# A change to a kernel

A Trainium2 kernel in raw Bass. Each change is traced through the code before it is run; then its result is given, and at the end why.

## The inputs

From the reference program:

~~~python
D_MODEL = 1024
BATCH = 1
SEQ = 2048
DEPTH = 2
GRID_W = 64
CTX_LEN = 256
N_EVEN = (DEPTH + 1) // 2
N_ODD = DEPTH // 2
EPS = 1e-6
GLA_HEADS = 4
GLA_DK = 64
GLA_DV = 128
GLA_GATE_RANK = 16
GLA_TAU = 16.0
GLA_CHUNK = 64
MLA_HEADS = 4
MLA_Q_RANK = 256
MLA_KV_RANK = 128
MLA_NOPE = 128
MLA_ROPE = 64
MLA_V = 128
ROPE_BASE = 10000.0
Q_BLOCK = 128
FOURIER_GROUPS = 4
FOURIER_GW = D_MODEL // FOURIER_GROUPS
D_FF = 2816
N_EXPERTS = 8
TOP_K = 2
D_FF_EXPERT = 3584
IN_SPLITS = (GLA_HEADS * GLA_DK, GLA_HEADS * GLA_DK, GLA_HEADS * GLA_DV, GLA_GATE_RANK, GLA_GATE_RANK,
             GLA_HEADS * GLA_DV, MLA_Q_RANK, MLA_KV_RANK, MLA_ROPE)
D_IN = (2 * GLA_HEADS * GLA_DK + 2 * GLA_HEADS * GLA_DV + 2 * GLA_GATE_RANK
        + MLA_Q_RANK + MLA_KV_RANK + MLA_ROPE)
MIX_WIDTH = GLA_HEADS * GLA_DV + MLA_HEADS * MLA_V
kernel_name = "hybrid_gla_mla_fnet_moe_dit"
~~~

The reference program's inputs, by name, type and shape:

~~~text
x: float32 [1, 2048, 1024]
c: float32 [1, 1024]
ctx: float32 [1, 256, 1024]
c_ctx: float32 [1024]
w_mod: float32 [2, 1024, 6144]
b_mod: float32 [2, 6144]
g_mix_pre: float32 [2, 1024]
g_mix_post: float32 [2, 1024]
g_ffn_pre: float32 [2, 1024]
g_ffn_post: float32 [2, 1024]
e_w_in: float32 [1, 1024, 2016]
e_w_gate_f: float32 [1, 16, 256]
e_b_gate_f: float32 [1, 256]
e_w_gate_b: float32 [1, 16, 256]
e_b_gate_b: float32 [1, 256]
e_gla_norm: float32 [1, 128]
e_q_norm: float32 [1, 256]
e_w_uq: float32 [1, 256, 768]
e_kv_norm: float32 [1, 128]
e_w_ukv: float32 [1, 128, 1024]
e_w_o: float32 [1, 1024, 1024]
e_w1: float32 [1, 1024, 2816]
e_w3: float32 [1, 1024, 2816]
e_w2: float32 [1, 2816, 1024]
o_w_o: float32 [1, 1024, 1024]
o_w_router: float32 [1, 1024, 8]
o_w1: float32 [1, 8, 1024, 3584]
o_w3: float32 [1, 8, 1024, 3584]
o_w2: float32 [1, 8, 3584, 1024]
~~~

## The kernel

This version passes the check below. Parts that the changes do not touch are left out, as marked.

~~~python
from contextlib import ExitStack
import numpy as np
import concourse.bass as bass
from concourse import mybir
F32 = mybir.dt.float32
U32 = mybir.dt.uint32
I32 = mybir.dt.int32
ALU = mybir.AluOpType
ACT = mybir.ActivationFunctionType
AXX = mybir.AxisListType.X
P = 128
BANK = 512
D = 1024
KD = D // P
SEQ = 2048
# ... lines 16 to 18 left out
NA = NT + NC
EPS = 1e-6
HEADS = 4
DK, DV = 64, 128
RANK = 16
QR, KVR, ROPE, NOPE = 256, 128, 64, 128
# ... lines 25 to 41 left out
    def sbuf(self, name, shape, dt=F32):
        return self.ctx.enter_context(self.nc.sbuf_tensor(f"{self.name}_{name}", shape, dt))
    def psum(self, name, shape, dt=F32):
        return self.ctx.enter_context(self.nc.psum_tensor(f"{self.name}_{name}", shape, dt))
    def sem(self, name):
        handle = self.ctx.enter_context(self.nc.semaphore(f"{self.name}_{name}"))
        self.numbers.append(handle.num)
        return handle
# ... lines 50 to 53 left out
def enter(nc, cc, w_mod, b_mod, g_mix_pre, g_ffn_pre, g_mix_post, g_ffn_post, src, w, dst, ident_d, cols_d, gate_d):
    NB = 4
    blocks = [(b * BANK, min(D_IN, (b + 1) * BANK)) for b in range(NB)]
    WIDE = 4 * BANK
# ... lines 58 to 64 left out
    with ExitStack() as ctx:
        m = Memory(nc, ctx, "en")
        W = m.sbuf("w", [P, KD, D_IN])
# ... lines 68 to 72 left out
        ACC = m.sbuf("acc", [P, 2, WIDE])
        onesP = m.sbuf("onesP", [P, 32])
        B = m.sbuf("b", [1, 2, WIDE])
# ... lines 76 to 102 left out
        ht_a, ht_v, banks_done, banks_a, banks_v = (m.sem(n) for n in ("ht_a", "ht_v", "banks_done", "banks_a", "banks_v"))
# ... lines 104 to 110 left out
        def _(sp):
            def chunk(c):
# ... lines 113 to 118 left out
                if k == 0:
                    if grp >= 2:
                        sp.wait_ge(row_done, grp - 1)
                    sp.dma_start(B[:, grp % 2], bm[l][:, q * WIDE:(q + 1) * WIDE]).then_inc(b_in[grp % 2], 16)
# ... lines 123 to 170 left out
        def _(pe):
# ... lines 172 to 210 left out
            def transposes(n):
                pe.wait_ge(xn_done, n + 1)
                if n:
                    pe.wait_ge(ht_a, n)
                    pe.wait_ge(ht_v, n)
# ... lines 216 to 218 left out
            def bank(n, b):
                a, z = blocks[b] if n >= NC else NEEDED[b]
                if n:
                    pe.wait_ge(banks_v if b % 2 else banks_a, 2 * (n - 1) + b // 2 + 1)
                for k in range(KD):
                    last = nc.tensor.matmul(psO[:, b, 0:z - a], HT[:, n % 2, k], W[:, k, a:z], start=k == 0, stop=k == KD - 1)
                last.then_inc(banks_done, 1)
# ... lines 226 to 229 left out
            for n in range(NA):
                pe.wait_ge(ht_a, n + 1)
                pe.wait_ge(ht_v, n + 1)
# ... lines 233 to 244 left out
        def _(act):
# ... lines 246 to 255 left out
            def front(n):
# ... lines 257 to 263 left out
                last.then_inc(ht_a, 1)
            def bank(n, b):
                a, z = blocks[b] if n >= NC else NEEDED[b]
                if n == 0 and b == 0:
                    act.wait_ge(o_cleared, 1)
                act.wait_ge(banks_done, NB * n + b + 1)
                if n >= 2 and b == 0:
                    act.wait_ge(o_stored[n % 2], 16 * (n // 2))
                nc.scalar.activation(O[:, n % 2, a:z], psO[:, b, 0:z - a], ACT.Copy).then_inc(banks_a, 1)
# ... lines 273 to 293 left out
        def _(dve):
# ... lines 295 to 333 left out
            def front(n):
# ... lines 335 to 341 left out
                last.then_inc(ht_v, 1)
            def weigh(c):
                grp, k = c // KD, c % KD
                dve.wait_ge(c_in[c % RING], 16 * (c // RING + 1))
                if k == 0:
                    dve.wait_ge(sil_done, 1)
                    dve.wait_ge(row_done, max(1, grp - 1))
                    last = nc.vector.tensor_scalar(ACC[:, grp % 2], CH[:, c % RING], SIL[:, k, 0:1], None, ALU.mult)
                else:
                    dve.wait_ge(chunk_added, c - KD)
                    last = nc.vector.scalar_tensor_tensor(ACC[:, grp % 2], CH[:, c % RING], SIL[:, k, 0:1], ACC[:, grp % 2], ALU.mult, ALU.add)
                last.then_inc(chunk_added, 1)
            def bank(n, b):
                a, z = blocks[b] if n >= NC else NEEDED[b]
                if n == 0 and b == 1:
                    dve.wait_ge(o_cleared, 1)
                dve.wait_ge(banks_done, NB * n + b + 1)
                if n >= 2 and b == 1:
                    dve.wait_ge(o_stored[n % 2], 16 * (n // 2))
                nc.vector.tensor_copy(O[:, n % 2, a:z], psO[:, b, 0:z - a]).then_inc(banks_v, 1)
# ... lines 362 to 377 left out
def dense(nc, mix_d, w_o, x0_d, gate0, cols, w1, w3, w2, gate1, x1_d, x2_d, ident_d, HX, clear):
    F = w1.shape[2]
    FW = 2 * P
    FC = F // FW
    NB = SEQ // BANK
    TB = BANK // P
    HB = BANK // 2
    HK = KD // 2
# ... lines 386 to 392 stand in the diff
    U2, U3, U4, C22, C12, C21 = range(1, 7)
    with ExitStack() as ctx:
        m = Memory(nc, ctx, "de")
        BIG = m.sbuf("big", [P, NT, D])
        TX = m.sbuf("tx", [P, 3, HK * HB])
        WR = m.sbuf("wr", [P, WRING, KD, FW])
# ... lines 399 to 404 stand in the diff
        eps = m.sbuf("eps", [P, 1])
        PS = m.psum("ps", [P, 8, BANK])
        YA = HX
        WO = BIG[:, 0:KD]
        MIX = [BIG[:, 8 + s] for s in range(2)]
# ... lines 410 to 418 stand in the diff
        XT = [HX[:, TB * p:TB * (p + 1)].rearrange("p t n -> p (t n)").rearrange("p (k n) -> p k n", k=KD) for p in range(NB)]
        n_clear = clear[0].shape[0] // P
# ... lines 421 to 428 left out
        sq_x0, root_x0, inv_x0, normed0, xt_done, ht_a, ht_v = (
            m.sem(n) for n in ("sq_x0", "root_x0", "inv_x0", "normed0", "xt_done", "ht_a", "ht_v"))
        w_in = [m.sem(f"w_in{s}") for s in range(WRING)]
# ... lines 432 to 437 stand in the diff
        sq_x, root_x, inv_x, normed = (m.sem(n) for n in ("sq_x", "root_x", "inv_x", "normed"))
        block = ctx.enter_context(nc.Block())
# ... lines 440 to 443 left out
        def rx(t):
            return BIG[:, 12 + t % RING] if t < NT - 1 else TX[:, 0]
        def settled_beside(n, lag):
            i = n % FC - 1 - lag
# ... lines 448 to 453 stand in the diff
        def _(sp):
            def load_mix(n):
# ... lines 456 to 466 left out
            def load_w(u):
                if u >= 2 * N:
                    return
                if u >= WRING:
                    sp.wait_ge(prod_done, PROD * (u - WRING + 1))
                sp.dma_start(WR[:, u % WRING], (w1v, w3v)[u % 2][u // 2 % FC]).then_inc(w_in[u % WRING], 16)
            def load_w2(n):
# ... lines 474 to 480 stand in the diff
                    sp.wait_ge(prod_done, PROD * 2 * N)
                elif t >= RING:
# ... lines 483 to 513 left out
            for n in range(N):
# ... lines 515 to 521 left out
                t = settled_beside(n, 1)
                if t is not None:
                    store_x2(t)
                t = settled_beside(n, 3)
                if t is not None and t + RING < NT - 1:
# ... lines 527 to 530 left out
            for t in range(NT - TB, NT):
# ... lines 532 to 535 left out
        def _(pe):
            pe.wait_ge(ident_in, 16)
            def turn_mix(n):
# ... lines 539 to 542 left out
                for k in range(KD):
                    last = nc.tensor.transpose(PS[:, k // 4, k % 4 * P:(k % 4 + 1) * P], MIX[n % 2][:, k * P:(k + 1) * P], ident[:, :])
                last.then_inc(mt_done, 1)
            def project_mix(n):
# ... lines 547 to 550 left out
                for h in range(2):
                    if n == 0:
                        pe.wait_ge(wo_in[h], 16)
                    for k in range(KD):
                        last = nc.tensor.matmul(PS[:, o_bank(n) + h], HM[n % 2][:, k], WO[:, k, h * BANK:(h + 1) * BANK],
                                                start=k == 0, stop=k == KD - 1)
                last.then_inc(o_done, 1)
            def turn_x(n):
# ... lines 559 to 561 left out
                elif n:
                    pe.wait_ge(ht_a, n)
                    pe.wait_ge(ht_v, n)
                for k in range(KD):
                    last = nc.tensor.transpose(PS[:, turn_bank(n) + k // 4, k % 4 * P:(k % 4 + 1) * P], XN[n % 2][:, k * P:(k + 1) * P], ident[:, :])
                last.then_inc(xt_done, 1)
            def up(u):
                n, w, s, p = u // 2, u % 2, u % WRING, u // 2 // FC
                def product(at, left, right, start=True):
                    for k in range(HK):
                        last = nc.tensor.matmul(PS[:, at, 0:HB], left[:, k], right[:, k], start=start and k == 0, stop=k == HK - 1, skip_group_check=not start)
                    last.then_inc(prod_done, 1)
                pe.wait_ge(w_in[s], 16 * (u // WRING + 1))
                if u % (2 * FC) == 0:
                    pe.wait_ge(ht_a, min(TB * (p + 1), NT))
                    pe.wait_ge(ht_v, min(TB * (p + 1), NT))
                if u:
                    pe.wait_ge(comb, COMB * (u - 1) + C22)
# ... lines 580 to 592 stand in the diff
                pe.wait_ge(q_done, u + 1)
                product(u % 2, quarter(s, 0, 1), tokens(p, 1, 0), start=False)
                if w:
# ... lines 596 to 623 stand in the diff
                    turn_mix(n + 1)
                project_mix(n)
                if n:
                    turn_x(n - 1)
            up(0)
            turn_x(NT - 1)
# ... lines 630 to 637 stand in the diff
            act.wait_ge(eps_set, 1)
            def take_mix(n):
                act.wait_ge(mt_done, n + 1)
                if n >= 2:
                    act.wait_ge(o_done, n - 1)
                nc.scalar.activation(HM[n % 2][:, 4:8], PS[:, 1].rearrange("p (k n) -> p k n", k=4), ACT.Copy).then_inc(hm_a, 1)
            def norm_o(n):
# ... lines 645 to 647 left out
                nc.scalar.activation(XN[n % 2].rearrange("p (h n) -> p h n", h=2), PS[:, o_bank(n):o_bank(n) + 2], ACT.Square,
# ... lines 649 to 656 left out
            def modulate(n):
                act.wait_ge(xt_done, n + 1)
                act.wait_ge(const_in, 32)
                for k in range(4, 8):
                    last = nc.scalar.activation(XT[n // TB][:, k, n % TB * P:(n % TB + 1) * P], PS[:, turn_bank(n) + 1, (k - 4) * P:(k - 3) * P],
                                                ACT.Identity, bias=mod[:, 0, k:k + 1], scale=mod[:, 1, k:k + 1])
                last.then_inc(ht_a, 1)
            def keep(u):
                n, w = u // 2, u % 2
                act.wait_ge(prod_done, PROD * u + P1)
                if w == 0 and n:
                    act.wait_ge(a_done, MULT * (n - 1) + 1)
                if w == 1 and n:
                    act.wait_ge(comb, COMB * (u - 2) + U2)
                nc.scalar.activation(TMP[:, w, 0], PS[:, u % 2, 0:HB], ACT.Copy).then_inc(q_done, 1)
            def silu(u):
                act.wait_ge(prod_done, PROD * u + P2)
                act.wait_ge(comb, COMB * u + U2)
                nc.scalar.activation(TMP[:, 0, 0], PS[:, u % 2, 0:HB], ACT.Silu).then_inc(s_done, 1)
                for q, made in ((3, C22), (1, C12), (2, C21)):
# ... lines 677 to 683 stand in the diff
                nc.scalar.activation(junk, YA[:, t], ACT.Square, accum_out=stat[:, 1, 0, t:t + 1]).then_inc(sq_y, 1)
                act.wait_ge(sq_y, t + 1)
                nc.scalar.activation(stat[:, 1, 1, t:t + 1], stat[:, 1, 0, t:t + 1], ACT.Sqrt, bias=eps[:, 0:1], scale=1.0 / D).then_inc(root_y, 1)
            def norm_x(t):
                act.wait_ge(summed, t + 1)
                nc.scalar.activation(junk, rx(t), ACT.Square, accum_out=stat[:, 1, 3, t:t + 1]).then_inc(sq_x, 1)
                act.wait_ge(sq_x, t + 1)
                nc.scalar.activation(stat[:, 1, 4, t:t + 1], stat[:, 1, 3, t:t + 1], ACT.Sqrt, bias=eps[:, 0:1], scale=1.0 / D).then_inc(root_x, 1)
# ... lines 692 to 701 left out
            for n in range(N):
                if n:
                    keep(2 * n)
# ... lines 705 to 717 stand in the diff
                    norm_y(t + 1)
                norm_x(t)
        @block.vector
        def _(dve):
            nc.vector.memset(eps[:, :], EPS).then_inc(eps_set, 1)
            def take_mix(n):
# ... lines 724 to 726 left out
                nc.vector.tensor_copy(HM[n % 2][:, 0:4], PS[:, 0].rearrange("p (k n) -> p k n", k=4)).then_inc(hm_v, 1)
            def add_x0(n):
# ... lines 729 to 732 left out
                nc.vector.scalar_tensor_tensor(XN[n % 2].rearrange("p (h n) -> p h n", h=2), PS[:, o_bank(n):o_bank(n) + 2],
# ... lines 734 to 743 left out
            def modulate(n):
                dve.wait_ge(xt_done, n + 1)
                for k in range(4):
# ... lines 747 to 784 stand in the diff
                nc.vector.tensor_tensor(T[:, 3], PS[:, 1 - u % 2, 0:HB], T[:, 2], ALU.add).then_inc(comb, 1)
# ... lines 786 to 791 stand in the diff
                if w:
                    made(C12)
                    hidden(3, 0, 1, 1, T[:, 1])
                product(P4)
                nc.vector.tensor_tensor(T[:, 2], T[:, 2], PS[:, 3, 0:HB], ALU.subtract).then_inc(comb, 1)
# ... lines 797 to 814 stand in the diff
                dve.wait_ge(inv_y, t + 1)
                nc.vector.scalar_tensor_tensor(YA[:, t], YA[:, t], stat[:, 1, 2, t:t + 1], G[:, :], ALU.mult, ALU.mult).then_inc(scaled, 1)
                dve.wait_ge(scaled, t + 1)
                dve.wait_ge(x1_in[t % RING], 16 * (t // RING + 1))
                nc.vector.tensor_tensor(rx(t), rx(t), YA[:, t], ALU.add).then_inc(summed, 1)
            def norm_x(t):
                dve.wait_ge(root_x, t + 1)
                nc.vector.reciprocal(stat[:, 1, 5, t:t + 1], stat[:, 1, 4, t:t + 1]).then_inc(inv_x, 1)
                dve.wait_ge(inv_x, t + 1)
                nc.vector.tensor_scalar(YA[:, t], rx(t), stat[:, 1, 5, t:t + 1], None, ALU.mult).then_inc(normed, 1)
            take_mix(0)
            for n in range(NT):
                if n + 1 < NT:
                    take_mix(n + 1)
                add_x0(n)
# ... lines 830 to 844 stand in the diff
                if t is not None:
                    add_x(t)
# ... lines 847 to 854 stand in the diff
                if t + 1 < NT:
                    add_x(t + 1)
                norm_x(t)
            dve.wait_ge(normed, NT)
        @block.gpsimd
        def _(pool):
            pool.memset(ZERO[:, :], 0.0).then_inc(zero_set, 1)
            pool.wait_ge(zero_set, 1)
            def weight_sums(u):
                w, s = u % 2, u % WRING
                pool.wait_ge(w_in[s], 16 * (u // WRING + 1))
                if u >= 2:
                    pool.wait_ge(prod_done, PROD * (u - 1))
                else:
                    pool.wait_ge((mt_done, o_done)[u], NT)
                A11, A12, A21, A22 = (quarter(s, i, j) for i in range(2) for j in range(2))
                nc.gpsimd.tensor_tensor(SM[w][:, 0], A11, A21, ALU.subtract).then_inc(w_sums, 1)
                pool.wait_ge(w_sums, SUMS * u + S3)
                nc.gpsimd.tensor_tensor(A21, A21, A22, ALU.add).then_inc(w_sums, 1)
                pool.wait_ge(w_sums, SUMS * u + S1)
# ... lines 875 to 883 stand in the diff
def mla_prepare(nc, proj_d, q_norm, kv_norm, rope_tok, ident_d, ckvT, krT, ckv, cqT):
    W = D_IN - COL_CQ
    KV, KR = COL_CKV - COL_CQ, COL_KR - COL_CQ
    RING = 4
    with ExitStack() as ctx:
# ... lines 889 to 891 left out
        N = m.sbuf("n", [P, 2, QR])
# ... lines 893 to 948 left out
        def _(dve):
            nc.vector.memset(eps[:, :], EPS).then_inc(eps_set, 1)
            dve.wait_ge(const_in, 48)
            def normalise(n):
# ... lines 953 to 967 left out
                nc.vector.tensor_scalar(N[:, s], x[:, 0:QR], stat[:, n, 4:5], None, ALU.mult)
# ... lines 969 to 993 left out
def mla_attend(nc, w_uqT, w_uq_rope, w_ukT, w_ukv, rope_feat, ident_d, ckvT, krT, ckv, cqT, mix_d, w2_d, wt_d):
# ... lines 995 to 1005 left out
    HB = BANK // 2
    FC = w2_d.shape[1] // (2 * P)
    PIECES = NE * FC * 2
    PER_T = PIECES // NT
    with ExitStack() as ctx:
# ... lines 1011 to 1022 left out
        MX = m.sbuf("mx", [P, HEADS * DV])
# ... lines 1024 to 1026 left out
        BR = m.sbuf("br", [P, RING, 2, 2, HB])
# ... lines 1028 to 1057 left out
        def _(sp):
# ... lines 1059 to 1079 left out
            for t in range(NT):
# ... lines 1081 to 1086 left out
                sp.dma_start(rows(mix_d[:, HEADS * DV:2 * HEADS * DV], t), MX[:, :]).then_inc(m_out, 16)
# ... lines 1088 to 1091 left out
        def _(pool):
            for i in range(PIECES):
                s = i % RING
                B11, B12, B21, B22 = (BR[:, s, h, c] for h in range(2) for c in range(2))
# ... lines 1096 to 1098 left out
                nc.gpsimd.tensor_tensor(BT[:, s, 0], B12, B11, ALU.subtract).then_inc(bt_made, 1)
                nc.gpsimd.tensor_tensor(BT[:, s, 2], B22, B12, ALU.subtract).then_inc(bt_made, 1)
                pool.wait_ge(bt_made, 4 * i + 1)
                nc.gpsimd.tensor_tensor(BT[:, s, 1], B22, BT[:, s, 0], ALU.subtract).then_inc(bt_made, 1)
                pool.wait_ge(bt_made, 4 * i + 3)
                nc.gpsimd.tensor_tensor(BT[:, s, 3], BT[:, s, 1], B21, ALU.subtract).then_inc(bt_made, 1)
# ... lines 1105 to 1273 left out
def gla(nc, proj_d, w_gate, b_gate, cum_d, rest_d, mask_d, ident_d, g, mix_d):
    C = P // 2
    QK = HEADS * DK
    W = HEADS * DV
# ... lines 1278 to 1287 left out
    with ExitStack() as ctx:
# ... lines 1289 to 1303 left out
        S = m.sbuf("s", [P, 2 * NA, HEADS, DV])
# ... lines 1305 to 1330 left out
        rooted, inverted, gained, mixed, stored = (m.sem(n) for n in ("rooted", "inverted", "gained", "mixed", "stored"))
# ... lines 1332 to 1338 left out
        def _(sp):
# ... lines 1340 to 1362 left out
            for i, t in enumerate(backward):
                if i == 0:
                    sp.wait_ge(d_done, NA)
                if i >= NR:
                    sp.wait_ge(mixed, i - NR + 1)
                    sp.dma_start(rows(mix_d[:, 0:W], backward[i - NR] - NC), O[:, backward[i - NR] - NC]).then_inc(stored, 16)
                sp.dma_start(R[:, i % NR], rows(proj_d[:, COL_R:COL_CQ], t)).then_inc(r_in[i % NR], 16)
            for i in range(NT - NR, NT):
                sp.wait_ge(mixed, i + 1)
# ... lines 1372 to 1483 left out
        def _(act):
# ... lines 1485 to 1502 left out
            def take(t):
# ... lines 1504 to 1506 left out
                nc.scalar.activation(S[C:P, b:b + 2].rearrange("p c h v -> p c (h v)"), psS[C:P, :], ACT.Copy).then_inc(ds_out, 1)
# ... lines 1508 to 1534 left out
        def _(dve):
# ... lines 1536 to 1538 left out
            def gates(t):
# ... lines 1540 to 1548 left out
                nc.vector.scalar_tensor_tensor(LA[:, grp % 2, j], NEG[:, j], 2.0, psU[:, :], ALU.mult, ALU.subtract).then_inc(u_out, 1)
# ... lines 1550 to 1610 left out
            def add(i):
                ps, o = psS if i % 2 else psT, O[:, backward[i] - NC]
                dve.wait_ge(outer_done, i + 1)
                nc.vector.tensor_tensor(o, o, ps[:, 0], ALU.add).then_inc(summed, 1)
# ... lines 1615 to 1665 left out
def fourier(nc, HX, tw1_d, tw2_d, dft_d, alt_d, wa_d, wb_d, x_d, order_d, gate, cols_mix, cols, w_router, iota_d, tri_d, ones_d, rows_d, level_d, x_out, xs_d,
# ... lines 1667 to 1675 left out
    with ExitStack() as ctx:
# ... lines 1677 to 1707 left out
        TMP = m.sbuf("tmp", [P, 2, 2, NE])
# ... lines 1709 to 1722 left out
        H = [HX[:, 4 * j:4 * j + 4] for j in range(4)]
# ... lines 1724 to 1735 left out
        a_done, at_out, al_out = m.sem("a_done"), m.sem("at_out"), m.sem("al_out")
# ... lines 1737 to 1739 left out
        sq_x, root_x, inv_x, normed, tr_done, ht_a, ht_v = (m.sem(n) for n in ("sq_x", "root_x", "inv_x", "normed", "tr_done", "ht_a", "ht_v"))
# ... lines 1741 to 1809 left out
            def bank():
                n = count[0]
                count[0] += 1
                return n
# ... lines 1814 to 2240 left out
NE = 8
UNIT = 32
HALVES = (128, 144, 176, 224)
NS = len(HALVES)
LIST = 32
JOBS = LIST - 1
# ... lines 2247 to 2265 left out
def finish(nc, ys_d, POS, GK, x_d, order_d, gate, out):
    DEPTH = 6
    with ExitStack() as ctx:
# ... lines 2269 to 2280 left out
        first, mixed, squared, rooted, inverted, scaled, summed = (
# ... lines 2282 to 2325 left out
        def _(dve):
            nc.vector.memset(eps[:, :], EPS).then_inc(eps_set, 1)
            dve.wait_ge(const_in, 16)
            def mix(t):
                s = t % DEPTH
                dve.wait_ge(first, t + 1)
                nc.vector.scalar_tensor_tensor(Y[:, s, 1], Y[:, s, 1], GK[:, 1, t:t + 1], Y[:, s, 0], ALU.mult, ALU.add).then_inc(mixed, 1)
# ... lines 2333 to 2344 left out
def experts(nc, xs_d, cols, ident_d, w1, w3, w2, wt, CT, GG, GK, ys_d):
    F = w1.shape[2]
    FW = 2 * P
    FC = F // FW
    HK = KD // 2
    HM = max(HALVES)
    TILES = -(-2 * HM // P)
    LOW = 7
    YW = (2 * HM - 2 * P) * D // P
    TURNS = {FC - 4: tuple(range(TILES)), FC - 3: tuple(range(TILES, 2 * TILES))}
    with ExitStack() as ctx:
# ... lines 2356 to 2361 left out
        YA = m.sbuf("ya", [P, 2 * YW])
        YM = m.sbuf("ym", [P, LOW, BANK])
        YO = m.sbuf("yo", [P, 2, 2, BANK])
        SA = m.sbuf("sa", [P, 3, P])
        W1 = m.sbuf("w1", [P, 2, KD, FW])
        W3 = m.sbuf("w3", [P, 2, KD, FW])
        W2 = m.sbuf("w2", [P, 2, 2, D])
        WT = m.sbuf("wt", [P, 2, 4, BANK])
        SM = m.sbuf("sm", [P, 2, 3, HK, P])
        TMP = m.sbuf("tmp", [P, 2, 4, HM])
        A = m.sbuf("a", [P, 2, 2 * HM])
        PS = m.psum("ps", [P, 8, BANK])
        const_in, share, share_made = (m.sem(n) for n in ("const_in", "share", "share_made"))
        passed_sp, passed_pool, passed_act, passed_pe, passed_dve = (m.sem(n) for n in ("passed_sp", "passed_pool", "passed_act", "passed_pe", "passed_dve"))
        w1_in, w3_in, w2_in = ([m.sem(f"{n}{s}") for s in range(2)] for n in ("w1_in", "w3_in", "w2_in"))
        x_in, tr_done, half_a, half_v, t_made = (m.sem(n) for n in ("x_in", "tr_done", "half_a", "half_v", "t_made"))
# ... lines 2378 to 2383 left out
        y_done, y_added = ([m.sem(f"{n}{t}") for t in range(len(HALVES))] for n in ("y_done", "y_added"))
        stored, y_free = m.sem("stored"), m.sem("y_free")
        left, mixed, c_made = m.sem("left"), m.sem("mixed"), m.sem("c_made")
# ... lines 2387 to 2405 left out
        def quarter(W, s, i, j):
            return W[:, s, j * HK:(j + 1) * HK, i * P:(i + 1) * P]
        @block.sync
        def _(sp):
# ... lines 2410 to 2431 left out
            for t, h in enumerate(HALVES):
                n, ahead = sized(sp, t)
                per, job = counts(h)
                with sp.Fori(0, n) as i:
# ... lines 2436 to 2468 left out
                    y0 = sp.snap(((j & 1) * YW).with_bounds(min_val=0, max_val=YW))
                    wide = [p for p in outs(h) if p[0] == 1 and p[3] == 0]
                    tails = [p for p in outs(h) if p[0] > 1]
                    pieces = 2 + len(wide) + len(tails)
# ... lines 2473 to 2499 left out
        def _(pool):
            def weight_sums(u, s, w, pairs):
                W, ready = ((W1, w1_in), (W3, w3_in))[w]
                pool.wait_ge(ready[s], pairs * 16 + 16)
                pool.wait_ge(prod["p3"], u + 1)
                A11, A12, A21, A22 = (quarter(W, s, i, j) for i in range(2) for j in range(2))
                nc.gpsimd.tensor_tensor(SM[:, w, 0], A11, A21, ALU.subtract).then_inc(sums["s3"], 1)
                pool.wait_ge(sums["s3"], u + 1)
                nc.gpsimd.tensor_tensor(A21, A21, A22, ALU.add).then_inc(sums["s1"], 1)
                pool.wait_ge(sums["s1"], u + 1)
                nc.gpsimd.tensor_tensor(SM[:, w, 1], A21, A11, ALU.subtract).then_inc(sums["s2"], 1)
                pool.wait_ge(sums["s2"], u + 1)
                nc.gpsimd.tensor_tensor(SM[:, w, 2], A12, SM[:, w, 1], ALU.subtract).then_inc(sums["s4"], 1)
            def left_sums(i, j, f, t, h):
                per, job = counts(h)
                pool.wait_ge(a_second, j * FC + (f + 2))
                if not isinstance(f, int) or f:
                    pool.wait_ge(y_done[t], i * job + f * per)
                done = (j * (FC - 1) + f) * 4
                A11, A21, A12, A22 = (A[:, b, r * P:(r + 1) * P] for b in range(2) for r in range(2))
                nc.gpsimd.tensor_tensor(SA[:, 1], A11, A21, ALU.subtract).then_inc(left, 1)
                pool.wait_ge(left, done + 1)
                nc.gpsimd.tensor_tensor(A21, A21, A22, ALU.add).then_inc(left, 1)
                pool.wait_ge(left, done + 2)
                nc.gpsimd.tensor_tensor(SA[:, 0], A21, A11, ALU.subtract).then_inc(left, 1)
                pool.wait_ge(left, done + 3)
                nc.gpsimd.tensor_tensor(SA[:, 2], A12, SA[:, 0], ALU.subtract).then_inc(left, 1)
            def recombine(i, j, t, h):
                per, job = counts(h)
                M1, M2, M3, M4, M5, M6, M7 = (YM[:, q] for q in range(LOW))
# ... lines 2530 to 2564 left out
        def _(pe):
# ... lines 2566 to 2582 left out
            for t, h in enumerate(HALVES):
# ... lines 2584 to 2589 left out
                with pe.Fori(0, n) as i:
                    j = pe.snap((i + ahead).with_bounds(min_val=0, max_val=JOBS))
                    at = side(pe, j)
                    def tokens(a, b):
                        return [XT[:, bass.ds(at, 1), a * HK + k, b * h:(b + 1) * h].rearrange("p a n -> p (a n)") for k in range(HK)]
                    def token_sum(q):
                        return [TX[:, bass.ds(at, 1), q, k, 0:h].rearrange("p a n -> p (a n)") for k in range(HK)]
                    def up(g, s, w, hooks):
                        W, u = (W1, W3)[w], g * 2 + w
                        def product(name, bank, left, right, start=True):
                            for k in range(HK):
                                last = nc.tensor.matmul(PS[:, bank, 0:h], left[:, k], right[k], start=start and k == 0, stop=k == HK - 1,
                                                        skip_group_check=not start)
                            last.then_inc(prod[name], 1)
# ... lines 2604 to 2627 left out
                    def lower(f, s, pair):
                        plain = isinstance(f, int) and f == FC - 1
                        g = j * FC + f
                        B = [[W2[:, s, b, c * BANK:(c + 1) * BANK] for c in range(2)] for b in range(2)]
                        A11, S1, A12, A22 = (A[:, b, r * P:(r + 1) * P] for b in range(2) for r in range(2))
                        S2, S3, S4 = (SA[:, q] for q in range(3))
# ... lines 2634 to 2641 left out
                        def bank(o):
                            if o < 3:
                                pe.wait_ge(y_added[t], first + 1)
                            else:
                                pe.wait_ge(y_added[t], first + (o - 1))
                            return 4 + o % 3
# ... lines 2648 to 2756 left out
                def quarter(a, b, k):
                    cols_b = bass.ds(half, HM) if b else slice(0, HM)
                    return XT[:, pick, a * HK + k, cols_b].rearrange("p a n -> p (a n)")
                def out(q, k):
                    return TX[:, pick, q, k].rearrange("p a n -> p (a n)")
                def made(part):
                    k = part % HK
                    if step == 0 and part < HK:
                        last = nc.vector.tensor_tensor(out(0, k), quarter(0, 1, k), quarter(0, 0, k), ALU.subtract)
                        if k == HK - 1:
                            last.then_inc(a_part, 1)
                    elif step == 0:
                        nc.vector.tensor_tensor(out(2, k), quarter(1, 1, k), quarter(0, 1, k), ALU.subtract)
                    elif part < HK:
                        if k == 0:
                            dve.wait_ge(a_part, j * 2 + 1)
                        last = nc.vector.tensor_tensor(out(1, k), quarter(1, 1, k), out(0, k), ALU.subtract)
                        if k == HK - 1:
                            last.then_inc(a_part, 1)
                    else:
                        if k == 0:
                            dve.wait_ge(a_part, j * 2 + 2)
                        last = nc.vector.tensor_tensor(out(3, k), out(1, k), quarter(1, 0, k), ALU.subtract)
                        if k == HK - 1:
                            last.then_inc(t_made, 1)
# ... lines 2782 to 2806 left out
                        def product(name):
                            dve.wait_ge(prod[name], u + (3 if name == "p3" else 1))
# ... lines 2809 to 2886 left out
def build(nc, a, out):
# ... lines 2888 to 2892 left out
    mix = scratch("mix", [SEQ, D])
# ... lines 2894 to 2897 left out
    wt = nc.dram_tensor("wt", [NE, a["o_w2"].shape[1] // (2 * P), P, 4, BANK], F32).ap()
# ... lines 2899 to 2909 left out
    with ExitStack() as ctx:
# ... lines 2911 to 2914 left out
        with ExitStack() as inner:
            HX = Memory(nc, inner, "hx").sbuf("h", [P, NT, D])
# ... lines 2917 to 2946 left out
    S = np.concatenate([-sin[:, :q], sin[:, :q], -sin[:, q:], sin[:, q:]], 1).astype(f)
# ... lines 2948 to 2951 left out
    for d, upto, after in (("f", j <= i, j > i), ("b", j >= i, j < i)):
# ... lines 2953 to 3018 left out
~~~

## The check

Each version is built for the chip and then run in the instruction-level simulator with its race detector on. The run must end, and the outputs must be finite and agree with the reference within bounds. A version can fail by a data race, a semaphore race, a deadlock, NaN or inf, wrong values, a read of memory that it has not written, or a refusal by the build. The simulator fills memory that was never written with NaN and refuses most reads of bytes that still belong to an earlier tile. The race detector takes semaphore waits and drains, with what follows from them, as order. Queue order serves between TensorE's matmuls and transposes, except in the row-tile case below; on another engine it does not order a compute instruction's write after an earlier compute instruction's read, whatever the distance. It also counts as data races, when nothing orders them, two engines on one PSUM bank and 32-partition quadrant, reads included; two matmuls from different row tiles of one tiling mode into one bank and quadrant; and two Pool instructions in which different Q7 cores both read or both write the same 16 partitions, the cores being counted from each operand's start partition. A wait on an engine's compute instruction covers its earlier compute instructions. Most reads of SBUF or PSUM bytes last written under another tensor's name are refused, padding included.

## Change 1, to the kernel above

~~~diff
--- before.py
+++ after.py
@@ -386,7 +386,10 @@
     N = FC * NB
     RING = 3
     WRING = 3
-    PER = TB * 2
+    PAIRS = TB // 2
+    LOW = 7
+    PER = PAIRS * LOW
+    LSUMS, RSUMS = 4, 4
     PROD, SUMS, COMB, MULT = 7, 4, 6, 4
     P1, P6, P7, P2, P5, P3, P4 = range(1, 8)
     S3, S1, S2, S4 = range(1, 5)
@@ -399,6 +402,8 @@
         W2 = m.sbuf("w2", [P, 2, 2, D])
         G = m.sbuf("g", [P, D])
         ZERO = m.sbuf("zero", [P, D])
+        MX = m.sbuf("mx", [P, PER - 2 * TB, BANK])
+        SA = m.sbuf("sa", [P, 3, PAIRS, P])
         ident = m.sbuf("ident", [P, P])
         mod = m.sbuf("mod", [P, 2, KD])
         stat = m.sbuf("stat", [P, 2, 6, NT])
@@ -410,9 +415,11 @@
         HM = [BIG[:, 10 + s].rearrange("p (k n) -> p k n", k=KD) for s in range(2)]
         X0 = [BIG[:, 12 + s] for s in range(2)]
         XN = [BIG[:, 14 + s] for s in range(2)]
-        ACC = BIG[:, 0:TB]
+        ACC = [BIG[:, q // 2, q % 2 * BANK:(q % 2 + 1) * BANK] for q in range(2 * TB)] + [MX[:, q] for q in range(PER - 2 * TB)]
+        WT = [BIG[:, 5, BANK:D], BIG[:, 9, BANK:D], BIG[:, 7, 0:BANK]]
         SM = [BIG[:, at:at + 2].rearrange("p a n -> p (a n)")[:, 0:3 * HK * P].rearrange("p (s k n) -> p s k n", s=3, k=HK) for at in (8, 4)]
-        A = BIG[:, 6:8].rearrange("p b (h n) -> p b h n", h=2)
+        A = BIG[:, 6].rearrange("p (h n) -> p h n", h=2)
+        AV = A.rearrange("p h (r t n) -> p h t r n", t=2, n=P)
         TMP = BIG[:, 10:12].rearrange("p w (q n) -> p w q n", q=4)
         junk = BIG[:, 15]
         TXv = [TX[:, s].rearrange("p (k n) -> p k n", k=HK) for s in range(3)]
@@ -432,6 +439,7 @@
         w2_in = [m.sem(f"w2_in{s}") for s in range(2)]
         w_sums, t_made, prod_done, q_done, comb = (m.sem(n) for n in ("w_sums", "t_made", "prod_done", "q_done", "comb"))
         s_done, a_done, y_done, y_added = (m.sem(n) for n in ("s_done", "a_done", "y_done", "y_added"))
+        a_sums, w2_sums, y_mixed, y_whole = (m.sem(n) for n in ("a_sums", "w2_sums", "y_mixed", "y_whole"))
         x1_in = [m.sem(f"x1_in{s}") for s in range(RING)]
         x2_stored = [m.sem(f"x2_stored{s}") for s in range(RING)]
         sq_y, root_y, inv_y, scaled, summed = (m.sem(n) for n in ("sq_y", "root_y", "inv_y", "scaled", "summed"))
@@ -448,6 +456,25 @@
             return (n // FC - 1) * TB + i if n >= FC and 0 <= i < TB else None
         def quarter(s, i, j):
             return WR[:, s, j * HK:(j + 1) * HK, i * P:(i + 1) * P]
+        def plain(n):
+            return n % FC == FC - 1
+        def whole(n):
+            return n // FC * ((FC - 1) * PER + 2 * TB) + n % FC * PER
+        def nth_sums(n):
+            return n - n // FC
+        def mix(eng, ops, p, r):
+            M1, M2, M3, M4, M5, M6, M7 = (ACC[r * LOW + q] for q in range(LOW))
+            mixed, pieces = (p * PAIRS + r) * 3, (p * PAIRS + r) * 4
+            ops.tensor_tensor(M6, M1, M6, ALU.add).then_inc(y_mixed, 1)
+            ops.tensor_tensor(M2, M1, M2, ALU.add).then_inc(y_whole, 1)
+            eng.wait_ge(y_mixed, mixed + 1)
+            ops.tensor_tensor(M7, M6, M7, ALU.add).then_inc(y_mixed, 1)
+            eng.wait_ge(y_whole, pieces + 1)
+            ops.tensor_tensor(M1, M6, M5, ALU.add).then_inc(y_mixed, 1)
+            eng.wait_ge(y_mixed, mixed + 3)
+            ops.tensor_tensor(M3, M1, M3, ALU.add).then_inc(y_whole, 1)
+            ops.tensor_tensor(M4, M7, M4, ALU.subtract).then_inc(y_whole, 1)
+            ops.tensor_tensor(M5, M7, M5, ALU.add).then_inc(y_whole, 1)
         def tokens(p, i, j):
             return XT[p][:, i * HK:(i + 1) * HK, j * HB:(j + 1) * HB]
         @block.sync
@@ -474,7 +501,7 @@
                 if n >= N:
                     return
                 if n >= 2:
-                    sp.wait_ge(y_done, PER * (n - 1))
+                    sp.wait_ge(y_done, whole(n - 1))
                 sp.dma_start(W2[:, n % 2], w2v[n % FC]).then_inc(w2_in[n % 2], 16)
             def load_x1(t):
                 if t == NT - 1:
@@ -580,13 +607,13 @@
                 product(u % 2, quarter(s, 0, 0), tokens(p, 0, 0))
                 pe.wait_ge(w_sums, SUMS * u + S2)
                 if u % (2 * FC) == 0:
-                    pe.wait_ge(t_made, 4 * (p + 1))
+                    pe.wait_ge(t_made, 4 * p + 3)
                 if u:
                     pe.wait_ge(comb, COMB * (u - 1) + C12)
                 else:
                     pe.wait_ge(ht_a, NT - 1)
                     pe.wait_ge(ht_v, NT - 1)
-                product(2, SM[w][:, 1], TXv[1])
+                product(2, SM[w][:, 1], TXv[1 - p % 2])
                 if u:
                     pe.wait_ge(comb, COMB * (u - 1) + C21)
                 product(3, SM[w][:, 0], tokens(p, 0, 1))
@@ -596,28 +623,42 @@
                     pe.wait_ge(s_done, MULT * n + 1)
                 elif u:
                     pe.wait_ge(a_done, MULT * (n - 1) + 1)
-                product(1 - u % 2, quarter(s, 1, 0), TXv[0])
+                product(1 - u % 2, quarter(s, 1, 0), TXv[p % 2])
                 pe.wait_ge(comb, COMB * u + U2)
                 pe.wait_ge(w_sums, SUMS * u + S4)
                 product(2, SM[w][:, 2], tokens(p, 1, 1))
                 pe.wait_ge(comb, COMB * u + U3)
+                if u % (2 * FC) == 0:
+                    pe.wait_ge(t_made, 4 * (p + 1))
                 product(3, quarter(s, 1, 1), TXv[2])
             def down(n):
-                pe.wait_ge(a_done, MULT * (n + 1))
-                pe.wait_ge(w2_in[n % 2], 16 * (n // 2 + 1))
-                for j in range(PER):
-                    i = n * PER + j
+                B = [[W2[:, n % 2, f, h * BANK:(h + 1) * BANK] for h in range(2)] for f in range(2)]
+                def bank(i):
                     if i >= 4:
                         pe.wait_ge(y_added, i - 3)
                     else:
                         pe.wait_ge(scaled0, NT)
                         pe.wait_ge(ht_a, NT)
                         pe.wait_ge(ht_v, NT)
-                    t, h = j // 2, j % 2
-                    for f in range(2):
-                        last = nc.tensor.matmul(PS[:, 4 + i % 4], A[:, n % 2, f, t * P:(t + 1) * P], W2[:, n % 2, f, h * BANK:(h + 1) * BANK],
-                                                start=f == 0, stop=f == 1)
-                    last.then_inc(y_done, 1)
+                    return PS[:, 4 + i % 4]
+                pe.wait_ge(w2_in[n % 2], 16 * (n // 2 + 1))
+                if plain(n):
+                    pe.wait_ge(a_done, MULT * (n + 1))
+                    for j in range(2 * TB):
+                        t, h = j // 2, j % 2
+                        out = bank(whole(n) + j)
+                        for f in range(2):
+                            last = nc.tensor.matmul(out, A[:, f, t * P:(t + 1) * P], B[f][h], start=f == 0, stop=f == 1)
+                        last.then_inc(y_done, 1)
+                    return
+                pe.wait_ge(a_sums, LSUMS * (nth_sums(n) + 1))
+                pe.wait_ge(w2_sums, RSUMS * (nth_sums(n) + 1))
+                for r in range(PAIRS):
+                    A11, A12, S1, A22 = AV[:, 0, 0, r], AV[:, 1, 0, r], AV[:, 0, 1, r], AV[:, 1, 1, r]
+                    S2, S3, S4 = (SA[:, q, r] for q in range(3))
+                    for q, (left, right) in enumerate(((A11, B[0][0]), (A12, B[1][0]), (S4, B[1][1]), (A22, WT[2]), (S1, WT[0]), (S2, WT[1]), (S3, B[0][1]))):
+                        out = bank(whole(n) + r * LOW + q)
+                        nc.tensor.matmul(out, left, right, start=True, stop=True).then_inc(y_done, 1)
             turn_mix(0)
             for n in range(NT):
                 if n + 1 < NT:
@@ -630,8 +671,8 @@
             up(1)
             for n in range(1, N):
                 up(2 * n)
+                down(n - 1)
                 up(2 * n + 1)
-                down(n - 1)
             down(N - 1)
         @block.scalar
         def _(act):
@@ -677,7 +718,7 @@
                     act.wait_ge(comb, COMB * u + made)
                     nc.scalar.activation(TMP[:, 0, q], TMP[:, 0, q], ACT.Silu).then_inc(s_done, 1)
             def norm_y(t):
-                act.wait_ge(y_added, ((t // TB + 1) * FC - 1) * PER + (t % TB + 1) * 2)
+                act.wait_ge(y_added, whole((t // TB + 1) * FC) - 2 * TB + 2 * (t % TB) + 2)
                 if t:
                     act.wait_ge(sq_y, t)
                     act.wait_ge(sq_x, max(0, t - 1))
@@ -705,13 +746,13 @@
                 silu(2 * n)
                 if n == 0:
                     modulate(NT - 1)
+                t = settled_beside(n, 2)
+                if t is not None:
+                    norm_x(t)
                 keep(2 * n + 1)
                 t = settled_beside(n, 0)
                 if t is not None:
                     norm_y(t)
-                t = settled_beside(n, 1)
-                if t is not None:
-                    norm_x(t)
             norm_y(NT - TB)
             for t in range(NT - TB, NT):
                 if t + 1 < NT:
@@ -747,38 +788,45 @@
                     last = nc.vector.tensor_scalar(XT[n // TB][:, k, n % TB * P:(n % TB + 1) * P], PS[:, turn_bank(n), k * P:(k + 1) * P],
                                                    mod[:, 1, k:k + 1], mod[:, 0, k:k + 1], ALU.mult, ALU.add)
                 last.then_inc(ht_v, 1)
-            def token_sums(p):
-                dve.wait_ge(ht_a, TB * (p + 1))
-                dve.wait_ge(ht_v, TB * (p + 1))
-                if p:
-                    dve.wait_ge(prod_done, PROD * 2 * FC * p)
-                nc.vector.tensor_tensor(TXv[0], tokens(p, 0, 1), tokens(p, 0, 0), ALU.subtract).then_inc(t_made, 1)
-                dve.wait_ge(t_made, 4 * p + 1)
-                nc.vector.tensor_tensor(TXv[1], tokens(p, 1, 1), TXv[0], ALU.subtract).then_inc(t_made, 1)
-                nc.vector.tensor_tensor(tokens(p, 0, 1), tokens(p, 1, 1), tokens(p, 0, 1), ALU.subtract).then_inc(t_made, 1)
-                dve.wait_ge(t_made, 4 * p + 3)
-                nc.vector.tensor_tensor(TXv[2], TXv[1], tokens(p, 1, 0), ALU.subtract).then_inc(t_made, 1)
+            def token_sum(p, q):
+                if q == 0:
+                    dve.wait_ge(ht_a, TB * (p + 1))
+                    dve.wait_ge(ht_v, TB * (p + 1))
+                last_u = 2 * FC * p - 1
+                if p and q != 1:
+                    dve.wait_ge(prod_done, PROD * last_u + (P6, 0, P5, P4)[q])
+                if q:
+                    dve.wait_ge(t_made, 4 * p + q)
+                T1, T2, T3 = TXv[p % 2], TXv[1 - p % 2], tokens(p, 0, 1)
+                out, left, right = ((T1, tokens(p, 0, 1), tokens(p, 0, 0)), (T3, tokens(p, 1, 1), tokens(p, 0, 1)),
+                                    (T2, tokens(p, 1, 1), T1), (TXv[2], T2, tokens(p, 1, 0)))[q]
+                nc.vector.tensor_tensor(out, left, right, ALU.subtract).then_inc(t_made, 1)
             def combine(u):
                 n, w = u // 2, u % 2
-                T, S, H = TMP[:, w], TMP[:, 0], A[:, n % 2]
+                T, S = TMP[:, w], TMP[:, 0]
+                following = (u + 1) // (2 * FC) if (u + 1) % (2 * FC) == 0 and u + 1 < 2 * N else None
                 def made(k):
                     dve.wait_ge(comb, COMB * u + k)
                 def product(k):
                     dve.wait_ge(prod_done, PROD * u + k)
                 def hidden(k, i, j, q, right):
                     dve.wait_ge(s_done, MULT * n + k)
-                    nc.vector.tensor_tensor(H[:, i, j * HB:(j + 1) * HB], S[:, q], right, ALU.mult).then_inc(a_done, 1)
+                    nc.vector.tensor_tensor(A[:, i, j * HB:(j + 1) * HB], S[:, q], right, ALU.mult).then_inc(a_done, 1)
                 product(P6)
                 dve.wait_ge(q_done, u + 1)
                 nc.vector.tensor_tensor(T[:, 1], PS[:, 2, 0:HB], T[:, 0], ALU.add).then_inc(comb, 1)
                 product(P7)
                 made(U2)
                 nc.vector.tensor_tensor(T[:, 2], PS[:, 3, 0:HB], T[:, 1], ALU.add).then_inc(comb, 1)
+                if following:
+                    token_sum(following, 0)
                 if w:
                     product(P2)
-                    if n >= 2:
-                        dve.wait_ge(y_done, PER * (n - 1))
+                    if n:
+                        dve.wait_ge(y_done, whole(n))
                     hidden(1, 0, 0, 0, PS[:, u % 2, 0:HB])
+                if following:
+                    token_sum(following, 1)
                 product(P5)
                 made(U3)
                 nc.vector.tensor_tensor(T[:, 1], PS[:, 1 - u % 2, 0:HB], T[:, 1], ALU.add).then_inc(comb, 1)
@@ -786,6 +834,8 @@
                 if w:
                     made(C22)
                     hidden(2, 1, 1, 3, T[:, 3])
+                if following:
+                    token_sum(following, 2)
                 product(P3)
                 made(C22)
                 nc.vector.tensor_tensor(T[:, 1], PS[:, 2, 0:HB], T[:, 1], ALU.add).then_inc(comb, 1)
@@ -797,18 +847,25 @@
                 if w:
                     made(C21)
                     hidden(4, 1, 0, 2, T[:, 2])
+                if following:
+                    token_sum(following, 3)
             def add(n):
-                c = n % FC
-                for j in range(PER):
-                    i = n * PER + j
-                    t, h = j // 2, j % 2
-                    acc = ACC[:, t, h * BANK:(h + 1) * BANK]
+                c, p = n % FC, n // FC
+                for j in range(2 * TB if plain(n) else PER):
+                    i = whole(n) + j
                     dve.wait_ge(y_done, i + 1)
+                    if plain(n):
+                        out, old = YA[:, p * TB + j // 2, j % 2 * BANK:(j % 2 + 1) * BANK], ACC[j // 4 * LOW + 1 + j % 4]
+                        if j % 4 == 0:
+                            dve.wait_ge(y_whole, 4 * (p * PAIRS + j // 4 + 1))
+                    else:
+                        out = old = ACC[j]
                     if c == 0:
-                        nc.vector.tensor_copy(acc, PS[:, 4 + i % 4]).then_inc(y_added, 1)
+                        if p and j == 0:
+                            dve.wait_ge(y_whole, 4 * PAIRS * p)
+                        nc.vector.tensor_copy(out, PS[:, 4 + i % 4]).then_inc(y_added, 1)
                     else:
-                        out = YA[:, n // FC * TB + t, h * BANK:(h + 1) * BANK] if c == FC - 1 else acc
-                        nc.vector.tensor_tensor(out, PS[:, 4 + i % 4], acc, ALU.add).then_inc(y_added, 1)
+                        nc.vector.tensor_tensor(out, PS[:, 4 + i % 4], old, ALU.add).then_inc(y_added, 1)
             def add_x(t):
                 dve.wait_ge(root_y, t + 1)
                 nc.vector.reciprocal(stat[:, 1, 2, t:t + 1], stat[:, 1, 1, t:t + 1]).then_inc(inv_y, 1)
@@ -830,15 +887,16 @@
                 if n:
                     modulate(n - 1)
                 if n == TB:
-                    token_sums(0)
+                    for q in range(4):
+                        token_sum(0, q)
                 norm_x0(n)
             for n in range(N):
                 combine(2 * n)
                 if n == 0:
                     modulate(NT - 1)
+                else:
+                    add(n - 1)
                 combine(2 * n + 1)
-                if (n + 1) % FC == 0 and n + 1 < N:
-                    token_sums((n + 1) // FC)
                 if n == FC:
                     dve.wait_ge(g1_in, 16)
                 t = settled_beside(n, 1)
@@ -847,8 +905,6 @@
                 t = settled_beside(n, 2)
                 if t is not None:
                     norm_x(t)
-                if n:
-                    add(n - 1)
             add(N - 1)
             add_x(NT - TB)
             for t in range(NT - TB, NT):
@@ -875,9 +931,45 @@
                 nc.gpsimd.tensor_tensor(SM[w][:, 1], A21, A11, ALU.subtract).then_inc(w_sums, 1)
                 pool.wait_ge(w_sums, SUMS * u + S2)
                 nc.gpsimd.tensor_tensor(SM[w][:, 2], A12, SM[w][:, 1], ALU.subtract).then_inc(w_sums, 1)
-            for u in range(2 * N):
-                weight_sums(u)
-                for t in range(2 * u, min(2 * u + 2, n_clear)):
+            def right_sums(n):
+                pool.wait_ge(w2_in[n % 2], 16 * (n // 2 + 1))
+                if n:
+                    pool.wait_ge(y_done, whole(n))
+                B11, B12, B21, B22 = (W2[:, n % 2, f, h * BANK:(h + 1) * BANK] for f in range(2) for h in range(2))
+                nc.gpsimd.tensor_tensor(WT[0], B12, B11, ALU.subtract).then_inc(w2_sums, 1)
+                pool.wait_ge(w2_sums, RSUMS * nth_sums(n) + 1)
+                nc.gpsimd.tensor_tensor(B12, B22, B12, ALU.subtract).then_inc(w2_sums, 1)
+                nc.gpsimd.tensor_tensor(WT[1], B22, WT[0], ALU.subtract).then_inc(w2_sums, 1)
+                pool.wait_ge(w2_sums, RSUMS * nth_sums(n) + 3)
+                nc.gpsimd.tensor_tensor(WT[2], WT[1], B21, ALU.subtract).then_inc(w2_sums, 1)
+            def left_sums(n):
+                def made(k):
+                    pool.wait_ge(a_sums, LSUMS * nth_sums(n) + k)
+                pool.wait_ge(a_done, MULT * (n + 1))
+                if n:
+                    pool.wait_ge(y_done, whole(n))
+                nc.gpsimd.tensor_tensor(SA[:, 1], AV[:, 0, 0], AV[:, 0, 1], ALU.subtract).then_inc(a_sums, 1)
+                made(1)
+                nc.gpsimd.tensor_tensor(AV[:, 0, 1], AV[:, 0, 1], AV[:, 1, 1], ALU.add).then_inc(a_sums, 1)
+                made(2)
+                nc.gpsimd.tensor_tensor(SA[:, 0], AV[:, 0, 1], AV[:, 0, 0], ALU.subtract).then_inc(a_sums, 1)
+                made(3)
+                nc.gpsimd.tensor_tensor(SA[:, 2], AV[:, 1, 0], SA[:, 0], ALU.subtract).then_inc(a_sums, 1)
+            weight_sums(0)
+            weight_sums(1)
+            for n in range(N):
+                if n + 1 < N:
+                    weight_sums(2 * n + 2)
+                if plain(n):
+                    for r in range(PAIRS):
+                        pool.wait_ge(y_added, whole(n) - PER + (r + 1) * LOW)
+                        mix(pool, nc.gpsimd, n // FC, r)
+                else:
+                    right_sums(n)
+                    left_sums(n)
+                if n + 1 < N:
+                    weight_sums(2 * n + 3)
+                for t in range(4 * n, min(4 * n + 4, n_clear)):
                     for c in clear:
                         pool.dma_start(rows(c, t), ZERO[:, :]).then_inc(cleared, 16)
             pool.wait_ge(cleared, 16 * n_clear * len(clear))
~~~

### Trace

**Step 1, the hunks in order.**
- Constants: `PAIRS = 2`, `PER = 14`, `LOW = 7`, and 4 sums per side.
- New SBUF `MX` [P,6,512] and `SA` [P,3,2,128].
- `ACC` becomes 14 banks (BIG 0-3 plus MX). `WT` takes half rows of BIG 5, 9 and 7. `A` shrinks to one slot in BIG 6, with view `AV`.
- Four semaphores; helpers `plain`, `whole`, `nth_sums`, `mix`.
- SP: the W2 load waits on `whole(n - 1)`.
- PE `up`: TX slots alternate with p, and the `t_made` waits split. `down`: seven products or the plain form, now between `up(2n)` and `up(2n+1)`.
- ACT: `norm_y` threshold; `norm_x` moves to lag 2.
- DVE: `token_sum` is spread through `combine`; `add` is rewritten and moved.
- Pool: `right_sums`, `left_sums`, `mix`; weight sums regrouped.

**Step 2, space and overlays.** Printed tensors in bytes: BIG 65536, HX 65536, TX 12288, WR 24576, W2 16384, G and ZERO 8192, MX 12288, SA 3072, ident 512, mod 64, stat 768, eps 4. The sum is 209220. The Trainium skill's SBUF page gives about 208 KiB usable, so about 3,600 bytes remain. Tensors of `build` in left-out lines are not printed; nothing printed fills that gap.
SM holds 1536 elements from BIG 8 and from BIG 4, ending at 9[0:512] and 5[0:512]. WT starts at 512 in rows 5 and 9 and uses 7[0:512]; A is row 6, TMP 10-11. No overlap. Old users are WO (0-7) and MIX (8-9). Pool passes `(mt_done, o_done)[u], NT` in `weight_sums(0)` and `(1)` before `right_sums(0)`.

**Step 3, algebra.** `AV[:, f, t, r]` gives A11=(0,0), A12=(1,0), A21=(0,1), A22=(1,1), with rows as tokens. `left_sums`: SA1=A11-A21 (S3), A21+A22 in place (S1), SA0=S1-A11 (S2), SA2=A12-S2 (S4). `right_sums`: WT0=B12-B11, B12 becomes B22-B12, WT1=B22-WT0, WT2=WT1-B21. The product list is A11B11, A12B21, S4B22, A22T4, S1T1, S2T2, S3T3: Winograd's seven.
`mix`: M6=U2, M2=C11, M7=U3, M1=U2+M5, M3=C12, M4=U3-M4=C21, M5=C22. Plain `add` reads `ACC[j // 4 * LOW + 1 + j % 4]`, M2 to M5, for (t,h) in order. The values are right.

**Step 4, counts.** FC=11, N=44. `whole(0)=0`, `whole(1)=14`, `whole(10)=140`, `whole(11)=148`, `whole(43)=584`; plain adds 8, so indices are continuous. `nth_sums(11)=10` follows ten low chunks. `mix` at n=10 waits `y_added` 133 then 140, the two halves of chunk 9. `norm_y(0)` waits 148-8+2=142, the first two plain adds. All agree.

**Step 5, ACC hazards on DVE and Pool.** Can DVE copy into ACC at n=11 before its own plain read has ended? `bank(i)` waits `y_added >= i-3`, and `add` waits `y_done i+1`, so adds through i-4 are finished. ACC[1], at i=149, was read at i=140; ACC[4], at 152, at 143; ACC[8], at 156, at 144. All are covered, and `y_whole >= 8` covers Pool.
Inside `mix`, M1 is overwritten after `y_whole` pieces+1, so M2's read has ended. M5 is overwritten after mixed+3, which covers M1's read of it. For r=1 the wait is `y_whole >= 5`, reachable only with all five increments.

**Step 6, A, SA, WT, W2.** A now has one slot. DVE's first `hidden` for n waits `y_done, whole(n)`; that is all of `down(n-1)`, itself behind `a_sums`, so Pool's and PE's reads are past. `left_sums` and `right_sums` wait the same before writing SA and WT. In-place A21 follows `made(1)`; in-place B12 follows +1. PE waits for all four sums of each kind. `load_w2(n)` waits `whole(n-1)`, the end of `down(n-2)`. Plain chunks are never altered by Pool.

**Step 7, token sums.** For p, T1 goes to TXv[p%2], block p-1's T2, last read by P6 of u=22p-1; q=0 waits `PROD * last_u + P6`. T2 goes to the old T1 slot, behind P5; T4 to TXv[2], behind P4. q=1 overwrites tokens(p,0,1) after `t_made 4p+1`, the end of q=0's read.
PE's P6 and P7 need T2 and T3: `4 * p + 3` covers q=0..2. P4 waits `4 * (p + 1)`. The index P6 uses, `1 - p % 2`, matches. Each wait in `combine(21)` is for a product of u=21, whose operands do not need the new sums, so no cycle forms.

**Step 8, first trips for a cycle.** PE: up0, up1, up2, down0, up3. Pool: sums 0, 1, 2, right(0), left(0), sums 3. up2 needs only sums 2. left(0) needs `a_done 4` from `combine(1)`. down0 drains through `add(0)`, behind `combine(2)`, whose products up2 has issued. up3 then finds sums 3, and `combine(3)` waits `y_done 14`, already issued.
At n=10 Pool runs sums 22, `mix`, sums 23; `mix` needs `add(9)`, after `combine(20)`, and up21 uses sums 21 from n=9. At n=11, `add(10)` waits `y_whole`, which depends on none of up22's successors. The last trip: `down(43)` is plain, `mix` waits `add(42)`, and `add(43)` follows. No cycle. SP's load order is in left-out lines; `down` coming earlier does not worsen its printed wait.

**Step 9, ACT.** Now n=14 runs norm_x(0), norm_y(2). norm_y(2) waits `sq_x 1`, just issued. `norm_x(t)` waits `summed t+1`, produced by DVE one trip earlier; `add_x(t)` needs root_y from ACT the trip before that. `junk` rewrites are each behind ACT's own `sq_y` or `sq_x` wait. norm_y(12) waits `sq_x 11`, satisfied after n=39.

**Step 10, reordered neighbours.** Could `combine(2n)` overwrite TMP[0,1] while `hidden(3)` of the previous combine reads it? `made(C21)` waits on a later DVE instruction, which covers it; S[2] is covered by `made(U2)` in the next. PSUM: `up` uses banks 0-3 and `down` 4-7; the first four outputs wait `scaled0`, `ht_a` and `ht_v` at NT. Each low product is a single matmul with `start=True` in its own bank, so the PSUM page's clearing of bits harms no open group.

**Step 11, weighing.** No fault survives. The riskiest new access is the single A slot, altered in place by Pool and rewritten by DVE; `dve.wait_ge(y_done, whole(n))` closes it. Residual doubt lies in the roughly 3,600 spare bytes and in the unseen SP lines. The forecast is that the version passes.

Verdict before the run: it passes the check (chance of passing: 84 in 100).

### Result

The version passed the check. It also gave the right result on a Trainium2 chip.

## Why change 1 passed

A near version failed with a data race:

~~~text
RaceCondition: Single-core race (core 0)
READ(hx_h) without proper synchronization with prior op WRITE(hx_h) which is Pool instruction #1252, but this READ is only synchronized with Pool instructions through #1234.
Prior Instruction I-25263 :  PL TensorTensor out=[dt.float32@hx_h_set:[[16384, 128], [1, 512]]] in=[dt.float32@de_big_set:[[16384, 128], [1, 512]], dt.float32@de_big_set+512:[[16384, 128], [1, 512]]] op=AluOpType.add  update:S[de_y_whole]++1
[cut]
~~~

From that version to this one:

~~~diff
--- before.py
+++ after.py
@@ -465,8 +465,7 @@
         def mix(eng, ops, p, r):
             M1, M2, M3, M4, M5, M6, M7 = (ACC[r * LOW + q] for q in range(LOW))
-            y0, y1 = (YA[:, p * TB + 2 * r + t] for t in range(2))
             mixed, pieces = (p * PAIRS + r) * 3, (p * PAIRS + r) * 4
             ops.tensor_tensor(M6, M1, M6, ALU.add).then_inc(y_mixed, 1)
-            ops.tensor_tensor(y0[:, 0:BANK], M1, M2, ALU.add).then_inc(y_whole, 1)
+            ops.tensor_tensor(M2, M1, M2, ALU.add).then_inc(y_whole, 1)
             eng.wait_ge(y_mixed, mixed + 1)
             ops.tensor_tensor(M7, M6, M7, ALU.add).then_inc(y_mixed, 1)
@@ -474,7 +473,7 @@
             ops.tensor_tensor(M1, M6, M5, ALU.add).then_inc(y_mixed, 1)
             eng.wait_ge(y_mixed, mixed + 3)
-            ops.tensor_tensor(y0[:, BANK:D], M1, M3, ALU.add).then_inc(y_whole, 1)
-            ops.tensor_tensor(y1[:, 0:BANK], M7, M4, ALU.subtract).then_inc(y_whole, 1)
-            ops.tensor_tensor(y1[:, BANK:D], M7, M5, ALU.add).then_inc(y_whole, 1)
+            ops.tensor_tensor(M3, M1, M3, ALU.add).then_inc(y_whole, 1)
+            ops.tensor_tensor(M4, M7, M4, ALU.subtract).then_inc(y_whole, 1)
+            ops.tensor_tensor(M5, M7, M5, ALU.add).then_inc(y_whole, 1)
         def tokens(p, i, j):
             return XT[p][:, i * HK:(i + 1) * HK, j * HB:(j + 1) * HB]
@@ -857,9 +856,9 @@
                     dve.wait_ge(y_done, i + 1)
                     if plain(n):
-                        out = YA[:, p * TB + j // 2, j % 2 * BANK:(j % 2 + 1) * BANK]
+                        out, old = YA[:, p * TB + j // 2, j % 2 * BANK:(j % 2 + 1) * BANK], ACC[j // 4 * LOW + 1 + j % 4]
                         if j % 4 == 0:
                             dve.wait_ge(y_whole, 4 * (p * PAIRS + j // 4 + 1))
                     else:
-                        out = ACC[j]
+                        out = old = ACC[j]
                     if c == 0:
                         if p and j == 0:
@@ -867,5 +866,5 @@
                         nc.vector.tensor_copy(out, PS[:, 4 + i % 4]).then_inc(y_added, 1)
                     else:
-                        nc.vector.tensor_tensor(out, PS[:, 4 + i % 4], out, ALU.add).then_inc(y_added, 1)
+                        nc.vector.tensor_tensor(out, PS[:, 4 + i % 4], old, ALU.add).then_inc(y_added, 1)
             def add_x(t):
                 dve.wait_ge(root_y, t + 1)
~~~

The easiest place to break is the sharing of HX: `YA = HX` and `XT[p]` is rows `TB * p` to `TB * (p + 1)` of it, so block p's results overwrite its own tokens.

In the near version Pool's `ops.tensor_tensor(y0[:, 0:BANK], M1, M2, ALU.add)` wrote HX. The message's inputs, `de_big` and `de_big+512`, are M1 and M2 at p=0, r=0. At n=10, `mix` waits for `y_added` 133, which `add(9)` reaches after `combine(20)`; Pool's preceding `weight_sums(22)` waits, of PE's products, only for `prod_done` 147, the end of u=20. Nothing holds `mix` behind `up(21)`, which still reads tokens of block 0. The message is cut before the reader; a matmul of `up(21)` is likely.

Here `mix` writes M2 to M5 inside ACC, and the first write through YA into a block's rows is DVE's plain `add`, from `old`. Its `dve.wait_ge(y_done, i + 1)` needs `down(10)`, and that waits `a_done, MULT * (n + 1)`, whose last `hidden` follows `product(P4)` of u=21. All token reads are over.

The rule, from the message and the code's aliasing: a write and any other access to the same bytes on different engines need an order through semaphores.

The trace in hindsight. The forecast was right. Steps 4 to 8 carried it, with ACC, A and sums closed by real waits. The HX overlay that broke the near version was never tested: Step 5 followed ACC only, and Step 11 named the single A slot as the riskiest access.

Step 6 says `down(n-1)` is "itself behind `a_sums`"; a plain `down` waits `a_done` instead, and there Pool has no reads of A, so the conclusion stands. Step 7's "Each wait in `combine(21)` is for a product of u=21" is too wide: `combine(21)` also waits for ACT's `q_done` and `s_done`, for `y_done` 140 and, in `token_sum`, for `ht_a` and `ht_v`. PE issues `down(9)` before `up(21)`, so still no cycle forms. Step 9 is one trip late on one number: "norm_y(12) waits `sq_x 11`, satisfied after n=39". `norm_x(10)` raises `sq_x` to 11 at n=38 (38 % 11 - 1 - 2 = 2, and 8 + 2 = 10).

Steps 2 and 8 left doubt over the roughly 3,600 spare bytes and the unseen SP lines; the pass settles both for this build.

To carry over. When a change moves partial results onto another engine, check every buffer that shares bytes with the destination, and find the wait that puts the last read of the old contents before the first new write.
